# A change to a kernel

A Trainium2 kernel in Tile for eight cores. Each change is traced through the code before it is run; then its result is given, and at the end why.

## The inputs

From the reference program:

~~~python
D_MODEL = 1024
BATCH = 1
SEQ = 256
DEPTH = 2
CONV_DIM = 512
CONV_WIDTH = 31
SB_HEADS = 8
SB_HEAD_DIM = 64
SB_DIM = SB_HEADS * SB_HEAD_DIM
SB_BLOCK = 128
GLA_HEADS = 4
GLA_DK = 128
GLA_DV = 128
GLA_KDIM = GLA_HEADS * GLA_DK
GLA_VDIM = GLA_HEADS * GLA_DV
GLA_GATE_RANK = 16
GLA_GATE_TAU = 16.0
GLA_CHUNK = 64
N_BRANCH = 3
IN_SIZES = (2 * CONV_DIM, 3 * SB_DIM, GLA_KDIM, GLA_KDIM, GLA_VDIM, GLA_VDIM, GLA_GATE_RANK, N_BRANCH * D_MODEL)
IN_COLS = 2 * CONV_DIM + 3 * SB_DIM + 2 * GLA_KDIM + 2 * GLA_VDIM + GLA_GATE_RANK + N_BRANCH * D_MODEL
D_FF = 2816
N_EXPERTS = 8
TOP_K = 2
D_FF_EXPERT = 3584
N_ADA = 6
EPS = 1e-6
kernel_name = 'hybrid_gated_conv_stickbreak_gla_moe'
_drawn_inputs = setup_float32
def setup_float32(seed: int = 0) -> dict:
    key = jax.random.key(0)
    ks = iter(jax.random.split(key, 40))
    def nrm(shape, scale):
        return jax.random.normal(next(ks), shape, jnp.float32) * scale
    def gain(shape):
        return 1.0 + nrm(shape, 0.02)
    L = DEPTH
    ND = (DEPTH + 1) // 2
    NM = DEPTH // 2
    return {
        'x': nrm((BATCH, SEQ, D_MODEL), 1.0),
        'c': nrm((BATCH, D_MODEL), 1.0),
        'ada_w': nrm((L, D_MODEL, N_ADA * D_MODEL), 0.5 * D_MODEL ** -0.5),
        'ada_b': nrm((L, N_ADA * D_MODEL), 0.02),
        'mix_pre_g': gain((L, D_MODEL)),
        'mix_post_g': gain((L, D_MODEL)),
        'ffn_pre_g': gain((L, D_MODEL)),
        'ffn_post_g': gain((L, D_MODEL)),
        'w_in': nrm((L, D_MODEL, IN_COLS), D_MODEL ** -0.5),
        'gla_a2': nrm((L, GLA_GATE_RANK, GLA_KDIM), GLA_GATE_RANK ** -0.5),
        'gla_a_b': nrm((L, GLA_KDIM), 0.02),
        'conv_dw': nrm((L, CONV_WIDTH, CONV_DIM), CONV_WIDTH ** -0.5),
        'conv_dw_b': nrm((L, CONV_DIM), 0.02),
        'conv_ln_g': gain((L, CONV_DIM)),
        'conv_ln_b': nrm((L, CONV_DIM), 0.02),
        'gla_norm_g': gain((L, GLA_VDIM)),
        'w_conv_out': nrm((L, CONV_DIM, D_MODEL), CONV_DIM ** -0.5),
        'w_sb_out': nrm((L, SB_DIM, D_MODEL), SB_DIM ** -0.5),
        'w_gla_out': nrm((L, GLA_VDIM, D_MODEL), GLA_VDIM ** -0.5),
        'w_o': nrm((L, D_MODEL, D_MODEL), D_MODEL ** -0.5),
        'ffn_w_gate': nrm((ND, D_MODEL, D_FF), D_MODEL ** -0.5),
        'ffn_w_up': nrm((ND, D_MODEL, D_FF), D_MODEL ** -0.5),
        'ffn_w_down': nrm((ND, D_FF, D_MODEL), D_FF ** -0.5),
        'router_w': nrm((NM, D_MODEL, N_EXPERTS), D_MODEL ** -0.5),
        'moe_w_gate': nrm((NM, N_EXPERTS, D_MODEL, D_FF_EXPERT), D_MODEL ** -0.5),
        'moe_w_up': nrm((NM, N_EXPERTS, D_MODEL, D_FF_EXPERT), D_MODEL ** -0.5),
        'moe_w_down': nrm((NM, N_EXPERTS, D_FF_EXPERT, D_MODEL), D_FF_EXPERT ** -0.5),
    }
def setup_float32(seed=0):
    import zlib
    import numpy as np
    out = dict(_drawn_inputs(seed))
    spreads = {}
    factors = {'mix_post_g': 2.83,
     'ffn_post_g': 4.062,
     'gla_a_b': 8.0,
     'conv_dw_b': 4.358,
     'conv_ln_g': 3.386,
     'gla_norm_g': 8.0}
    for name, (base, spread) in spreads.items():
        noise = np.random.default_rng([zlib.crc32(name.encode()), seed]).standard_normal(out[name].shape)
        drawn = base * np.exp(spread * noise) if base else spread * noise
        out[name] = __import__('jax').numpy.asarray(drawn.astype(out[name].dtype))
    for name, factor in factors.items():
        out[name] = (out[name] * factor).astype(out[name].dtype)
    return out
def setup_inputs():
    return {k: jnp.asarray(v).astype(jnp.bfloat16) for k, v in setup_float32(0).items()}
~~~

## The kernel

This version passes the check below. Parts that the changes do not touch are left out, as marked.

~~~python
from concourse import mybir
import concourse.bass as bass
F32 = mybir.dt.float32
BF = mybir.dt.bfloat16
H16 = mybir.dt.float16
AF = mybir.ActivationFunctionType
OP = mybir.AluOpType
AXL = mybir.AxisListType
AX = ("core_a", "core_b", "hbm")
HD = ("core_a", "core_b")
G8 = [list(range(8))]
EPS = 1e-6
def input_shard_spec():
    return {
        "ada_w": (None, None, AX),
        "ada_b": (None, AX),
        "gla_a2": (None, None, HD),
        "gla_a_b": (None, HD),
        "conv_dw": (None, None, AX),
        "conv_dw_b": (None, AX),
        "conv_ln_g": (None, AX),
        "conv_ln_b": (None, AX),
# ... lines 23 to 34 left out
def bc_mid(ap, n):
    p, f = ap.shape
    return ap.unsqueeze(1).broadcast_to([p, n, f])
def bc_last(ap, n):
    p, f = ap.shape
    return ap.unsqueeze(2).broadcast_to([p, f, n])
def kernel(tc, ins, outs):
    nc = tc.nc
    V, A, P, PE = nc.vector, nc.scalar, nc.gpsimd, nc.tensor
# ... lines 44 to 53 left out
    def ps(name, dt=F32, w=512):
        return psp.tile([128, w], dt, name=name, tag="bank")
    def dyn(w, base, width, stride):
        return w[:, bass.ds(pid * stride + base, width)].rearrange("(k p) f -> p k f", p=128)
    phase = [None, []]
    dep = mybir.DependencyInfo(mybir.DependencyClass.NoSync, mybir.DependencyReason.DATA)
    def after(r, *qs):
        for q in qs:
            tc.add_manual_dep(r.ins, q.ins.name, dep, reason="order")
        return r
    def busy(n, r):
        pw = ps("warm")
        for _ in range(n):
            r = after(PE.matmul(pw[:, 0:256], lhsT=idh[:], rhs=iof[:].rearrange("p a s -> p (a s)"), start=True, stop=True), r)
        return r
    def ACT(o, i, f, **kw):
        r = A.activation(o, i, f, **kw)
        if f in (AF.Exp, AF.Ln, AF.Tanh) and phase[0] is not None:
            tc.add_manual_dep(r.ins, phase[0].ins.name, dep, reason="table phase")
            phase[1].append(r)
        return r
    def set_phase(nm):
        p = A.preload_act_table_set(nm)
        for r in phase[1]:
            tc.add_manual_dep(p.ins, r.ins.name, dep, reason="table phase")
        phase[0], phase[1] = p, []
    def sigmoid(o, x):
        V.tensor_scalar_max(o, x, -80.0)
        ACT(o, o, AF.Exp, scale=-1.0)
        ACT(o, o, AF.Ln, bias=1.0)
        ACT(o, o, AF.Exp, scale=-1.0)
    def sig_mul(o, e, x):
        V.tensor_scalar_add(e, e, 1.0)
        V.reciprocal(e, e)
        V.tensor_tensor(o, x, e, OP.mult)
    def rsqrt(o, i, eps, scale=1.0):
        ACT(o, i, AF.Ln, bias=eps, scale=scale)
        ACT(o, o, AF.Exp, scale=-0.5)
    set_phase("natural_log_exp_and_others")
    zer = cst.tile([8, 512], H16, name="zer")
    V.memset(zer[:], 0.0)
    epst = cst.tile([128, 3], F32, name="epst")
    for i, v in enumerate((EPS, 1024 * EPS, 128 * EPS)):
        V.memset(epst[:, i:i + 1], v)
    onesf = cst.tile([128, 128], F32, name="onesf")
    V.memset(onesf[:], 1.0)
    negones = wk.tile([128, 128], F32, name="negones", tag="t1k", bufs=14)
    V.memset(negones[:], -1.0)
    idf = cst.tile([128, 128], F32, name="idf")
    P.affine_select(out=idf[:], in_=onesf[:], pattern=[[-1, 128]], compare_op=OP.is_equal, fill=0.0, base=0, channel_multiplier=1)
    idb = cst.tile([128, 128], BF, name="idb")
    V.tensor_copy(idb[:], idf[:])
    idh = cst.tile([128, 128], H16, name="idh")
    consts = [V.tensor_copy(idh[:], idf[:])]
    msk = cst.tile([128, 128], F32, name="msk")
    P.affine_select(out=msk[:], in_=onesf[:], pattern=[[1, 128]], compare_op=OP.is_gt, fill=0.0, base=0, channel_multiplier=-1)
    mneg = cst.tile([128, 128], BF, name="mneg")
    V.tensor_scalar(mneg[:], msk[:], 30000.0, -30000.0, OP.mult, OP.add)
    nu = cst.tile([128, 128], F32, name="nu")
    P.affine_select(out=nu[:], in_=negones[:], pattern=[[-1, 128]], compare_op=OP.is_ge, fill=0.0, base=0, channel_multiplier=1)
    nuh = cst.tile([128, 128], H16, name="nuh")
    consts.append(V.tensor_copy(nuh[:], nu[:]))
    noh = cst.tile([128, 128], H16, name="noh")
    V.memset(noh[:], -1.0)
    mg = cst.tile([128, 128], F32, name="mg")
    P.affine_select(out=mg[:], in_=onesf[:], pattern=[[1, 128]], compare_op=OP.is_ge, fill=0.0, base=0, channel_multiplier=-1)
    P.memset(mg[0:64, 64:128], 0.0)
    mgb = cst.tile([8, 8], BF, name="mgb")
    V.tensor_copy(mgb[:], mg[0:8, 0:8])
    smk = cst.tile([128, 256], F32, name="smk")
    V.memset(smk[:], 1.0)
    V.memset(smk[:].rearrange("p (n c) -> p n c", n=4)[:, :, 0:1], 0.0)
    sel = cst.tile([128, 2], F32, name="sel")
# ... lines 127 to 129 left out
    sel8 = cst.tile([128, 8, 2], F32, name="sel8")
# ... lines 131 to 133 left out
    selt = cst.tile([16, 128], F32, name="selt")
    consts.append(V.tensor_copy(selt[:], pst[0:16, 0:128]))
    ioi = cst.tile([128, 129], mybir.dt.int32, name="ioi")
    P.iota(ioi[:, 0:128], pattern=[[1, 128]], base=1, channel_multiplier=0)
    P.iota(ioi[:, 128:129], pattern=[[0, 1]], base=1, channel_multiplier=1)
    iof = cst.tile([128, 2, 128], H16, name="iof")
    V.tensor_copy(iof[:, 0, :], ioi[:, 0:128])
    V.tensor_scalar_add(iof[:, 1, :], iof[:, 0, :], 128.0)
    iop = cst.tile([128, 4], F32, name="iop")
# ... lines 143 to 145 left out
    onesh = cst.tile([8, 128], H16, name="onesh")
    V.memset(onesh[:], 1.0)
    rowsA = cst.tile([20, 128], BF, name="rowsA")
    nc.sync.dma_start(out=rowsA[0:8, :], in_=ins["c"].rearrange("o (k p) -> (o k) p", p=128))
    nc.scalar.dma_start(out=rowsA[8:20, :], in_=ins["ada_b"].rearrange("l (k p) -> (l k) p", p=128))
    xt = wk.tile([128, 2, 1024], BF, name="xt", tag="pt")
    for j in range(2):
        nc.sync.dma_start(out=xt[:, j, :], in_=ins["x"][0, 128 * j:128 * j + 128, :])
    xo = wk.tile([32, 1024], BF, name="xo", tag="pr2")
    rows = cst.tile([64, 128], BF, name="rows")
    rows2 = cst.tile([72, 128], BF, name="rows2")
# ... lines 157 to 159 left out
    rows3 = cst.tile([2, 128], BF, name="rows3")
    a2b = cst.tile([16, 2, 128], BF, name="a2b")
    P.dma_start(out=rows3[:], in_=ins["gla_a_b"][:, :])
    for i, n in enumerate(["mix_pre_g", "mix_post_g", "ffn_pre_g", "ffn_post_g"]):
        P.dma_start(out=rows[16 * i:16 * i + 16, :], in_=ins[n].rearrange("l (k p) -> (l k) p", p=128))
    P.dma_start(out=a2b[:], in_=ins["gla_a2"].rearrange("l r c -> r l c"))
    rwb = cst.tile([128, 8, 8], BF, name="rwb")
    def small_loads():
        nc.sync.dma_start(out=xo[:], in_=ins["x"][0][bass.ds(pid * 32, 32), :])
    adaw = [None, None]
    flight, budget, gate, lastmm = [], [3.5], [None], [None]
    sync_dep = mybir.DependencyInfo(mybir.DependencyClass.Sync, mybir.DependencyReason.DATA)
    def LD(out, in_):
        r = nc.sync.dma_start(out=out, in_=in_)
        if gate[0] is not None:
            tc.add_manual_dep(r.ins, gate[0].ins.name, sync_dep, reason="load window")
        if phase[0] is not None:
            kb = 2
            for q in out.shape:
                kb *= q
            kb *= (2 if out.shape[-1] < 256 else 1) / 340e3
            i, left = len(flight) - 1, budget[0] - kb
            while i >= 0 and left >= flight[i][1]:
                left -= flight[i][1]
                i -= 1
            if i >= 0:
                tc.add_manual_dep(r.ins, flight[i][0].ins.name, sync_dep, reason="few bytes in flight")
            flight.append((r, kb))
        return r
    def block(kind):
        if kind == "a":
            return wp.tile([128, 7168], BF, name="blka", tag="blka", bufs=5)
        return wp.tile([128, 5120], BF, name="blkb", tag="blkb", bufs=4)
    def part(b, o, *dims):
        n = 1
        for q in dims:
            n *= q
        v = b[:, o:o + n]
        if len(dims) == 2:
            return v.rearrange("p (a f) -> p a f", a=dims[0])
        return v.rearrange("p (a c f) -> p a c f", a=dims[0], c=dims[1])
    def load_ada(l):
        adaw[l] = part(block("a"), 0, 8, 768)
        src = ins["ada_w"][l].rearrange("(k p) f -> p k f", p=128)
        for h in range(2):
            LD(adaw[l][:, 4 * h:4 * h + 4, :], src[:, 4 * h:4 * h + 4, :])
    W = [dict(), dict()]
    def load_mixer(l):
# ... lines 208 to 212 left out
        def mk(nm, shape):
            if nm in ("wlr", "wo"):
                return wp.tile(shape, BF, name=nm, tag=nm, bufs=1)
            n = 1
            for q in shape[1:]:
                n *= q
            w = "b" if nm in ("wgt", "wco", "wsg") else "a"
            d["n" + w] += n
            return part(d[w], d["n" + w] - n, *shape[1:])
# ... lines 222 to 225 left out
    def load_mixer_lr(l):
        w, d, mk = ins["w_in"][l], W[l], W[l]["mk"]
        d["lr"] = mk("wlr", [128, 8, 80])
        LD(d["lr"][:, :, 0:64], dyn(w, 4096, 64, 64))
        LD(d["lr"][:, :, 64:80], w[:, 4608:4624].rearrange("(k p) f -> p k f", p=128))
    def load_mixer_k(l):
        w, d, hd, mk = ins["w_in"][l], W[l], pid // 2, W[l]["mk"]
        d["qk"] = mk("wqk", [128, 8, 128])
        LD(d["qk"][:, :, 0:64], dyn(w, 1024, 64, 64))
        LD(d["qk"][:, :, 64:128], dyn(w, 1536, 64, 64))
        d["gk"] = mk("wgk", [128, 8, 128])
        LD(d["gk"][:], w[:, bass.ds(hd * 128 + 3072, 128)].rearrange("(k p) f -> p k f", p=128))
        d["gq"] = mk("wgq", [128, 8, 128])
        LD(d["gq"][:], w[:, bass.ds(hd * 128 + 2560, 128)].rearrange("(k p) f -> p k f", p=128))
    def load_mixer_v(l):
        w, d, hd, mk = ins["w_in"][l], W[l], pid // 2, W[l]["mk"]
        d["v"] = mk("wv", [128, 8, 192])
        LD(d["v"][:, :, 0:64], dyn(w, 2048, 64, 64))
        LD(d["v"][:, :, 64:128], dyn(w, 3584, 64, 64))
        oth = hd * 256 + 64 - pid * 64
        LD(d["v"][:, :, 128:192], w[:, bass.ds(nc.snap(oth + 3584, min_val=3584, max_val=4032), 64)].rearrange("(k p) f -> p k f", p=128))
    def load_gates(l, cs=(0, 1, 2)):
        w, d = ins["w_in"][l], W[l]
        if 0 in cs:
            d["gt"] = d["mk"]("wgt", [128, 8, 3, 128])
        for c in cs:
            LD(d["gt"][:, :, c, :], dyn(w, 4624 + 1024 * c, 128, 128))
    def load_outs(l, parts=(0, 1)):
        d = W[l]
        if 0 not in parts:
            d["o"] = d["mk"]("wo", [128, 8, 128])
            LD(d["o"][:], ins["w_o"][l].rearrange("(k p) f -> p k f", p=128))
            return
        d["co"] = d["mk"]("wco", [128, 8, 128])
        src = ins["w_conv_out"][l].rearrange("(r c) f -> c r f", c=64)
        LD(d["co"][0:64], src)
        d["sg"] = d["mk"]("wsg", [128, 8, 128])
        LD(d["sg"][0:64], ins["w_sb_out"][l].rearrange("(r c) f -> c r f", c=64))
        LD(d["sg"][64:128], ins["w_gla_out"][l].rearrange("(r c) f -> c r f", c=64))
        if 1 not in parts:
            return
        d["o"] = d["mk"]("wo", [128, 8, 128])
        LD(d["o"][:], ins["w_o"][l].rearrange("(k p) f -> p k f", p=128))
    def load_ffn(n):
        d = W[0]
        if n == "gate":
            d["fa"] = block("a")
        if n != "down":
            d[n] = part(d["fa"], 2816 * (n == "up"), 8, 352)
            LD(d[n][:], ins["ffn_w_" + n][0].rearrange("(k p) f -> p k f", p=128))
            return
        d["down"] = part(block("b"), 0, 3, 1024)
        wd = ins["ffn_w_down"][0]
        LD(d["down"][:, 0:2, :], wd[0:256].rearrange("(k p) f -> p k f", p=128))
        LD(d["down"][0:96, 2, :], wd[256:352])
    MOE = []
    def load_gu(e, b=None, halves=(0, 1)):
        if 0 in halves:
            gu = part(block("a") if b is None else b, 0, 8, 896)
        else:
            gu = GU[e]
        one = e if isinstance(e, int) else bass.ds(e, 1)
        flat = lambda w: w if isinstance(e, int) else w.rearrange("o k f -> (o k) f")
        sg = flat(ins["moe_w_gate"][0, one]).rearrange("(k p) f -> p k f", p=128)
        su = flat(ins["moe_w_up"][0, one]).rearrange("(k p) f -> p k f", p=128)
        for h in halves:
            ks = slice(4 * h, 4 * h + 4)
            LD(gu[:, ks, 0:448], sg[:, ks, :])
            LD(gu[:, ks, 448:896], su[:, ks, :])
        if isinstance(e, int):
            GU[e] = gu
        return gu
    def load_dn(e, ps_=(0, 1)):
        dn = part(block("b"), 0, 4, 1024) if not isinstance(e, int) or DN[e] is None else DN[e]
        wd = ins["moe_w_down"][0, e] if isinstance(e, int) else ins["moe_w_down"][0, bass.ds(e, 1)].rearrange("o k f -> (o k) f")
        if 1 in ps_:
            (V if isinstance(e, int) and e in (1, 2) else P).memset(dn[64:128, 3, :], 0.0)
        w = 512 if isinstance(e, int) and e == 7 else 1024
        for c in range(0, 1024, w):
            cs = slice(c, c + w)
            if 0 in ps_:
                LD(dn[:, 0:2, cs], wd[0:256, cs].rearrange("(k p) f -> p k f", p=128))
            if 1 in ps_:
                LD(dn[:, 2, cs], wd[256:384, cs])
                LD(dn[0:64, 3, cs], wd[384:448, cs])
        if isinstance(e, int):
            DN[e] = dn
        return dn
    GU, DN = [None] * 8, [None] * 8
    load_ada(0)
# ... lines 316 to 318 left out
    vec = cst.tile([128, 84], F32, name="vec")
# ... lines 320 to 324 left out
    ce = cst.tile([128, 8], F32, name="ce")
    ce_i = ACT(ce[:], cT, AF.Exp, scale=-1.0)
    cond = cst.tile([128, 8], F32, name="cond")
    sig_mul(cond[:], ce[:], cT)
    chl = cst.tile([128, 8, 2], H16, name="chl")
    V.tensor_copy(chl[:, :, 0], cond[:])
    chl_i = V.tensor_tensor(chl[:, :, 1], cond[:], chl[:, :, 0], OP.subtract)
    def gather(ev, mine, pattern, kind="repeat"):
        with tc.collective(replica_groups=G8, shared_outs=[ev], sems=1) as cc:
            (r,) = cc.sems
            inc = cc.remote_dma_broadcast_einops(ev, mine, remote_sem=r, **{kind: pattern})
            cc.wait_inc(r, inc, acquire=[ev])
    def gather2(ev, mine, pattern, kind="repeat"):
        with tc.collective(replica_groups=G8, shared_outs=list(ev), sems=len(ev)) as cc:
            inc = [cc.remote_dma_broadcast_einops(e, m, remote_sem=q, **{kind: pattern}) for e, m, q in zip(ev, mine, cc.sems)]
            for e, i, q in zip(ev, inc, cc.sems):
                cc.wait_inc(q, i, acquire=[e])
    a2f = cst.tile([16, 2, 128], F32, name="a2f")
    def late_vectors():
# ... lines 344 to 347 left out
        vec2 = cst.tile([128, 72], F32, name="vec2")
        V.tensor_copy(vec2[:], prt2[:, 0:72])
        hvec2 = cst.tile([128, 72], F32, name="hvec2")
        hv_i.append(V.tensor_scalar_mul(hvec2[:], vec2[:], 0.5))
        gng = cst.tile([128, 2], F32, name="gng")
# ... lines 353 to 358 left out
    MOD = [None, None]
    def ada(l):
# ... lines 361 to 366 left out
        m0 = wk.tile([128, 6], F32, name=f"m0_{l}")
# ... lines 368 to 372 left out
        mod = cst.tile([128, 8, 6], F32, name=f"mod{l}")
        gather(mod[:], m0[:], "R p f -> S p R f")
        MOD[l] = mod
    def modulations(l):
# ... lines 377 to 382 left out
        for nm, sc, gi in (("am", 8, 0), ("af", 32, 2)):
            t = cst.tile([128, 8], F32, name=f"{nm}{l}")
            ADA0.append(V.scalar_tensor_tensor(t[:], m[:, sc:sc + 8], 1.0, g(gi), OP.add, OP.mult))
            d[nm] = t[:]
            t2 = cst.tile([128, 8], F32, name=f"{nm}x{l}")
            later += [ADA0[-1], V.tensor_scalar_mul(t2[:], t[:], 32.0)]
            d[nm + "32"] = t2[:]
        for nm, sc, gi in (("gm", 16, 1), ("gf", 40, 3)):
            t = cst.tile([128, 8], F32, name=f"{nm}{l}")
# ... lines 392 to 395 left out
    DG = []
    def build_dg(l):
        dg = cst.tile([128, 31, 128], BF, name="dg", tag="dg")
        for j in range(0, 31, 4):
            n = min(4, 31 - j)
            (V if l == 0 and j >= 20 else P).tensor_tensor(dg[:, j:j + n, :], bc_mid(idf[:], n), bc_last(hvec2[:, 31 * l + j:31 * l + j + n], 128), OP.mult)
        DG.append(dg)
    ss = wk.tile([128, 2], F32, name="ss")
    xq = wk.tile([128, 2, 1024], F32, name="xq", tag="big")
    rs0 = wk.tile([128, 2], F32, name="rs0")
# ... lines 406 to 408 left out
    rsd = wk.tile([128, 2, 128], F32, name="rsd", tag="t1k", bufs=14)
    rhl = wk.tile([128, 2, 2, 128], H16, name="rhl")
# ... lines 411 to 419 left out
    hT = wk.tile([128, 2, 8, 4, 32], H16, name="hT", tag="hT", bufs=2)
# ... lines 421 to 423 left out
    X = cst.tile([128, 8, 32], F32, name="X")
# ... lines 425 to 446 left out
    def sub_norm(y, gp, a32, sh, l, nm):
        v = wk.tile([128, 4, 8, 32], F32, name="nv", tag="big")
        sr = wk.tile([128, 5, 32], F32, name="sr", tag="sr")
        def fold(c, i, q):
            return V.reduce_sum(sr[:, c], v[:, i, q].rearrange("p k t -> p t k"), axis=AXL.X)
        def total(dst, a, b):
            return PE.matmul(dst[:, 0:32 * (b - a)], lhsT=onesf[:], rhs=sr[:, a:b].rearrange("p i t -> p (i t)"), start=True, stop=True)
        r = P.tensor_tensor(v[:, 3], X[:], X[:], OP.mult)
        if nm != "f0":
            tc.add_manual_dep(r.ins, hc_i[0].ins.name, dep, reason="behind the rows")
        X2 = wk.tile([128, 8, 32], F32, name="X2", tag="X2")
        P.tensor_scalar_mul(X2[:], X[:], 2.0)
        Xa = wk.tile([128, 8, 32], F32, name="Xa", tag="Xa")
# ... lines 460 to 463 left out
        sX = wk.tile([128, 32], F32, name="sX", tag="sX")
        A.copy(sX[:], pX[:, 0:32])
        yg = wk.tile([128, 8, 32], F32, name="yg", tag="t1", bufs=2)
# ... lines 467 to 484 left out
        rs = wk.tile([128, 32], F32, name="rs", tag="rs", bufs=2)
        rq = wk.tile([128, 32], F32, name="rq", tag="rq")
        xa = wk.tile([128, 8, 32], F32, name="xa", tag="t1", bufs=2)
        P.tensor_tensor(xa[:], yg[:], bc_last(a32, 32), OP.mult)
        lg = wk.tile([128, 32], F32, name="lg", tag="lg")
# ... lines 490 to 492 left out
        s2 = wk.tile([128, 32], F32, name="s2", tag="rs2", bufs=2)
        s3 = wk.tile([128, 32], F32, name="s3", tag="rs3", bufs=2)
# ... lines 495 to 499 left out
        rs2 = wk.tile([128, 32], F32, name="rs2", tag="rs", bufs=2)
# ... lines 501 to 505 left out
        ho = cst.tile([128, 256], H16, name="ho", tag="ho", bufs=2)
# ... lines 507 to 512 left out
        h32 = cst.tile([128, 8, 32], F32, name="h32", tag="h32")
        V.tensor_tensor(h32[:], xa[:], bc_last(sh, 32), OP.add)
        return h32, ho
    def gather_h(hp):
        ho = hp[1]
        hh = wk.tile([128, 2, 8, 4, 32], H16, name="hT", tag="hT", bufs=2)
        gather2([hh[:, i].rearrange("p r k t -> p r (k t)") for i in range(2)], [ho[:, 128 * i:128 * i + 128] for i in range(2)], "R p f -> S p R f")
        return hh
    def mixer(l, hT):
        d = W[l]
        def proj(name, wt, M):
            pt = ps(name)
            pv = pt[0:M, 0:256].rearrange("p (r t) -> p r t", r=8)
            for k in range(8):
                lastmm[0] = PE.matmul(pv, lhsT=wt[:, k, :], rhs=hT[:, k // 4, :, k % 4, :], start=(k == 0), stop=(k == 7))
            return pt
        def wt(nm, shape, dt=F32, bufs=1):
            n = 1
            for q in shape[1:]:
                n *= q
            sh = {"hc": "pt", "me": "pr2"}.get(nm)
            if sh:
                return wk.tile(shape, dt, name=nm, tag=sh)
            if dt == F32 and n <= 256:
                return wk.tile(shape, dt, name=nm, tag="t1k", bufs=14)
            return wk.tile(shape, dt, name=nm, tag=nm, bufs=bufs)
        set_phase("exp_and_others")
        plr = proj(f"plr{l}", d["lr"], 80)
        if l:
            load_gu(1)
            load_dn(0)
        glr = wt("glr", [16, 256])
        A.copy(glr[:], plr[64:80, 0:256])
        tl = wt("tl", [64, 256])
        ACT(tl[:], plr[0:64, 0:256], AF.Tanh, scale=0.5)
        pag = proj(f"pag{l}", d["ag"], 128)
        tg = wt("tg", [64, 256])
        ACT(tg[:], pag[64:128, 0:256], AF.Tanh, scale=0.5)
        set_phase("natural_log_exp_and_others")
        Y = wt("Y", [128, 158], H16)
# ... lines 553 to 572 left out
        qT = wt("qT", [64, 256], H16)
        A.mul(qT[:], pqk[0:64, 0:256], 0.125)
        kT = wt("kT", [64, 256], H16)
# ... lines 576 to 581 left out
        c1 = wk.tile([128, 2, 128], F32, name="c1", tag="c1")
# ... lines 583 to 587 left out
        def zz(dst, stop):
            PE.matmul(dst[:, 0:256], lhsT=kT[:, 0:128], rhs=qT[:], start=True, stop=stop)
        zz(pz, True)
        PE.matmul(pz[:, 256:384], lhsT=kT[:, 128:256], rhs=qT[:, 128:256], start=True, stop=True)
        pgk = proj(f"pgk{l}", d["gk"], 128)
        ki = wt("ki", [128, 256])
# ... lines 594 to 600 left out
        r = V.tensor_copy(st[:], pst[0:2, 0:256])
        gate[0] = r
        if l == 0:
            budget[0] = 6.0
            load_ada(1)
            LD(rwb[:], in_=ins["router_w"][0].rearrange("(k p) e -> p k e", p=128))
        else:
            load_gu(2)
            load_dn(1, (0,))
        ste = wt("ste", [16, 256])
        gather(ste[:], st[:], "R p f -> S (R p) f")
        za = wt("za", [128, 384])
        after(ACT(za[:], pz[:, 0:384], AF.Abs), c1_i)
        ACT(za[:], za[:], AF.Exp, scale=-1.0)
        ACT(za[:], za[:], AF.Ln, bias=1.0)
        pgq = proj(f"pgq{l}", d["gq"], 128)
# ... lines 617 to 622 left out
        ket = wt("ket", [128, 2, 128])
# ... lines 624 to 626 left out
        nlf = nl[:].rearrange("p a t -> p (a t)")
# ... lines 628 to 638 left out
        sc = wt("sc", [128, 2, 128])
        V.tensor_tensor(sc[:], psc[:, 0:256].rearrange("p (j c) -> p j c", j=2), bc_mid(mg[:], 2), OP.mult)
        pvv = [ps(f"pvv{l}{j}") for j in range(2)]
        vs = wt("vs", [128, 2, 192])
        pb = ps(f"pb{l}")
        for j in range(2):
            for k in range(8):
                r = PE.matmul(pvv[j][:, 0:192], lhsT=hc[:, k, 128 * j:128 * j + 128], rhs=d["v"][:, k, :], start=(k == 0), stop=(k == 7))
                if j and not k:
                    after(r, pb_i)
            A.copy(vs[:, j, :], pvv[j][:, 0:192])
            if not j:
                pb_i = after(PE.matmul(pb[:, 0:256], lhsT=selt[:], rhs=ste[:], start=True, stop=True), r)
        dd = wt("dd", [128, 128])
        V.scalar_tensor_tensor(dd[:], pb[:, 0:128], -1.0 / 512, c1[:, 0, :], OP.mult, OP.add)
        msq = wt("msq", [128, 128])
        ACT(msq[:], pb[:, 0:128], AF.Square, scale=1.0 / 512)
        V.scalar_tensor_tensor(msq[:], pb[:, 128:256], 1.0 / 512, msq[:], OP.mult, OP.subtract)
        V.tensor_scalar_max(msq[:], msq[:], 0.0)
        rsqrt(msq[:], msq[:], epst[:, 0:1])
        V.scalar_tensor_tensor(dd[:], dd[:], vec2[:, 64 + l:65 + l], msq[:], OP.mult, OP.mult)
        le = wt("le", [128, 128])
        le_i = V.tensor_scalar(le[:], dd[:], vec2[:, 66 + l:67 + l], -80.0, OP.add, OP.max)
        ACT(le[:], le[:], AF.Exp, scale=-1.0)
        ACT(le[:], le[:], AF.Ln, bias=1.0)
        ACT(le[:], le[:], AF.Exp, scale=-1.0)
        pgs_ = [None] * 3
        def gate_mm(c, ks=range(8), behind=None):
            if 0 in ks:
                pgs_[c] = ps(f"pg{l}{c}")
            pv = pgs_[c][:, 0:256].rearrange("p (r t) -> p r t", r=8)
            for k in ks:
                r = PE.matmul(pv, lhsT=d["gt"][:, k, c, :], rhs=hT[:, k // 4, :, k % 4, :], start=(k == 0), stop=(k == 7))
                if behind is not None:
                    after(r, behind)
        gate_mm(0, range(3))
        S = []
        pda, pdb = ps(f"pda{l}"), ps(f"pdb{l}")
        pds = [pda[:, 0:128], pdb[:, 0:128], pda[:, 128:256]]
        for n in range(3):
            p0 = 64 * (n % 2)
            PE.matmul(pds[n], lhsT=ket[p0:p0 + 64, n // 2, :], rhs=vs[p0:p0 + 64, n // 2, 64:192], start=True, stop=True)
        for n in range(3):
            s = wt(f"S{n}", [128, 128])
            if n == 0:
                V.tensor_copy(s[:], pds[0])
            else:
                S_i = V.scalar_tensor_tensor(s[:], S[-1][:], ebp[:, 64 * n + 63:64 * n + 64], pds[n], OP.mult, OP.add)
            S.append(s)
        pp = ps(f"pp{l}")
        zz(pp, False)
        PE.matmul(pp[:, 0:128], lhsT=idb[:], rhs=mneg[:], start=False, stop=False)
        PE.matmul(pp[:, 0:256], lhsT=nuh[:], rhs=nlf[:, 0:256], start=False, stop=False)
        PE.matmul(pp[:, 128:256], lhsT=noh[:], rhs=nlf[:, 256:384], start=False, stop=True)
        pp2 = ps(f"pp2{l}")
        PE.matmul(pp2[:, 0:128], lhsT=kT[:, 128:256], rhs=qT[:, 128:256], start=True, stop=False)
        PE.matmul(pp2[:, 0:128], lhsT=idb[:], rhs=mneg[:], start=False, stop=False)
        PE.matmul(pp2[:, 0:128], lhsT=nuh[:], rhs=nlf[:, 256:384], start=False, stop=True)
        att = wt("att", [128, 384], H16)
        ACT(att[:, 0:256], pp[:, 0:256], AF.Exp)
        ACT(att[:, 256:384], pp2[:, 0:128], AF.Exp)
        osq = wt("osq", [128, 256])
        ors = wt("ors", [64, 256])
        ot = wt("ot", [64, 256])
        po = [ps(f"po{l}{j}") for j in range(2)]
        for j in range(2):
            PE.matmul(po[j][:, 0:128], lhsT=vs[:, j, 64:192], rhs=sc[:, j, :], start=True, stop=False)
        for n in range(1, 4):
            c0 = 64 * (n % 2)
            po_i = PE.matmul(po[n // 2][:, c0:c0 + 64], lhsT=S[n - 1][:], rhs=qd[:, 64 * n:64 * n + 64], start=False, stop=(n % 2 == 1))
        vsb = wt("vsb", [128, 2, 64], H16)
        V.tensor_copy(vsb[:], vs[:, :, 0:64])
        pso = ps(f"pso{l}")
        after(PE.matmul(pso[0:64, 0:256], lhsT=vsb[:, 0, :], rhs=att[:, 0:256], start=True, stop=False), po_i)
        PE.matmul(pso[0:64, 128:256], lhsT=vsb[:, 1, :], rhs=att[:, 256:384], start=False, stop=True)
        payc = wt("payc", [64, 256], H16)
        for h in range(2):
            hs = slice(64 * h, 64 * h + 64)
            r = after(V.scalar_tensor_tensor(payc[:, 128 * h:128 * h + 128], dd[hs], vec2[hs, 66 + l:67 + l], le[hs], OP.add, OP.mult), S_i)
        after(V.tensor_copy(pay[0:64, 0:256], pso[0:64, 0:256]), r)
        for j in range(2):
            cs = slice(128 * j, 128 * j + 128)
            ACT(osq[:, cs], po[j][:, 0:128], AF.Square)
            pon = ps(f"pon{l}{j}")
            pon_i = PE.matmul(pon[0:64, 0:128], lhsT=onesf[:, 0:64], rhs=osq[:, cs], start=True, stop=True)
            V.scalar_tensor_tensor(ot[:, cs], po[j][0:64, 0:128], gng[0:64, l:l + 1], sgg[:, cs], OP.mult, OP.mult)
            rsqrt(ors[:, cs], pon[0:64, 0:128], epst[0:64, 2:3])
            gate[0] = V.tensor_tensor(pay[64:128, cs], ot[:, cs], ors[:, cs], OP.mult)
        evc = wk.tile([64, 8, 256], H16, name="evc", tag="evc")
        ev = wk.tile([128, 2, 8, 128], H16, name="ev", tag="ev")
        gather2([evc[:], ev[:, 0], ev[:, 1]], [payc[:], pay[:, 0:128], pay[:, 128:256]], "R p f -> S p R f")
        if l == 0:
            load_ffn("gate")
        else:
            load_dn(2, (0,))
        set_phase("exp_and_others")
        eg3 = [wt(f"eg{c}", [128, 256]) for c in range(3)]
        for c in range(3):
            gate_mm(c, range(0 if c else 3, 8), pon_i)
            ACT(eg3[c][:], pgs_[c][:, 0:256], AF.Tanh, scale=0.5)
        set_phase("natural_log_exp_and_others")
        pco = ps(f"pco{l}")
        pyb, pyg = [[ps(f"{n}{l}{h}") for h in range(2)] for n in ("pyb", "pyg")]
        for r in range(8):
            fl = dict(start=(r == 0), stop=(r == 7))
            PE.matmul(pco[:, 0:256], lhsT=d["co"][0:64, r, :], rhs=evc[:, r, :], **fl)
        ma = wt("ma", [128, 256])
        V.scalar_tensor_tensor(ma[:], eg3[0][:], 1.0, pco[:, 0:256], OP.add, OP.mult)
        mb = wt("mb", [128, 256])
        mc = wt("mc", [128, 256])
        m16 = wt("m16", [128, 256], H16)
        for h in range(2):
            cs = slice(128 * h, 128 * h + 128)
            for r in range(8):
                fl = dict(start=(r == 0), stop=(r == 7))
                PE.matmul(pyb[h][:, 0:128], lhsT=d["sg"][0:64, r, :], rhs=ev[0:64, h, r, :], **fl)
                r_ = PE.matmul(pyg[h][:, 0:128], lhsT=d["sg"][64:128, r, :], rhs=ev[64:128, h, r, :], **fl)
            V.scalar_tensor_tensor(mb[:, cs], eg3[1][:, cs], 1.0, pyb[h][:, 0:128], OP.add, OP.mult)
            V.scalar_tensor_tensor(mc[:, cs], eg3[2][:, cs], 1.0, pyg[h][:, 0:128], OP.add, OP.mult)
            V.tensor_add(mb[:, cs], mb[:, cs], ma[:, cs])
            late[0] = V.tensor_add(m16[:, cs], mb[:, cs], mc[:, cs])
        me = wt("me", [128, 2, 8, 128], H16)
        py = [ps(f"py{l}{i}") for i in range(2)]
# ... lines 762 to 768 left out
        else:
            load_dn(1, (1,))
        gather2([me[:, i] for i in range(2)], [m16[:, 128 * i:128 * i + 128] for i in range(2)], "R p f -> S p R f")
        yo = wt("yo", [128, 8, 32])
        for i in range(2):
            for r in range(8):
                lastmm[0] = PE.matmul(py[i][:, 0:128], lhsT=d["o"][:, r, :], rhs=me[:, i, r, :], start=(r == 0), stop=(r == 7))
            gate[0] = A.mul(yo[:, 4 * i:4 * i + 4, :], py[i][:, 0:128].rearrange("p (s t) -> p s t", s=4), 0.5)
        ye = wt("ye", [128, 8, 32])
        gather(ye[:], yo[:], "R p S f -> S p R f", kind="rearrange")
# ... lines 779 to 782 left out
        else:
            load_gu(3)
            load_dn(2, (1,))
            load_dn(3, (0,))
        return ye
    def evac(pt, banks):
        for k in range(8):
            src = banks[k // 2][:, 256 * (k % 2):256 * (k % 2) + 256].rearrange("p (s t) -> p s t", s=8)
            if k % 2:
                gate[0] = V.tensor_scalar_mul(pt[:, :, k, :], src, 0.5)
            else:
                A.mul(pt[:, :, k, :], src, 0.5)
    def exchange(pt, nm):
        pr = wk.tile([128, 2, 8, 128], H16, name="pr", tag="pr2")
        last = lastmm[0]
        gather2([pr[:, i] for i in range(2)], [pt[:, :, 4 * i:4 * i + 4, :].rearrange("p s k t -> p s (k t)") for i in range(2)], "R p S f -> S p R f", kind="rearrange")
        acc = [ps(f"acc_{nm}{i}") for i in range(2)]
        for _ in range(10):
            PE.matmul(acc[0][:, 0:256], lhsT=idh[:], rhs=pt[:, 7], start=True, stop=True)
        for i in range(2):
            for r in range(8):
                lastmm[0] = PE.matmul(acc[i][:, 0:128], lhsT=idh[:], rhs=pr[:, i, r, :], start=(r == 0), stop=(r == 7))
        lastmm[0] = last
        return [a[:, 0:128].rearrange("p (k t) -> p k t", k=4) for a in acc]
    def ffn(hT):
        d = W[0]
        set_phase("exp_and_others")
        act = wk.tile([128, 3, 256], H16, name="act", tag="hs", bufs=2)
        for i, M in enumerate((128, 128, 96)):
            pg, pu = ps(f"fg{i}"), ps(f"fu{i}")
            for pt, wn in ((pg, "gate"), (pu, "up")):
                pv = pt[0:M, 0:256].rearrange("p (r t) -> p r t", r=8)
                for k in range(8):
                    lastmm[0] = PE.matmul(pv, lhsT=d[wn][:, k, 128 * i:128 * i + M], rhs=hT[:, k // 4, :, k % 4, :], start=(k == 0), stop=(k == 7))
            if i == 0:
                load_mixer_k(1)
# ... lines 819 to 821 left out
            e = wk.tile([128, 256], F32, name="fe", tag="th", bufs=2)
            ACT(e[0:M], pg[0:M, 0:256], AF.Tanh, scale=0.5)
            V.scalar_tensor_tensor(e[0:M], e[0:M], 1.0, pg[0:M, 0:256], OP.add, OP.mult)
            late[0] = V.tensor_tensor(act[0:M, i, :], e[0:M], pu[0:M, 0:256], OP.mult)
        banks = [ps(f"fd{b}") for b in range(4)]
        for m in range(8):
            dst = banks[m // 2][:, 256 * (m % 2):256 * (m % 2) + 256]
            for i, M in enumerate((128, 128, 96)):
                lastmm[0] = PE.matmul(dst, lhsT=d["down"][0:M, i, 128 * m:128 * m + 128], rhs=act[0:M, i, :], start=(i == 0), stop=(i == 2))
        pt = wk.tile([128, 8, 8, 32], H16, name="pt", tag="pt", bufs=1)
        evac(pt, banks)
# ... lines 833 to 837 left out
    def route(hl, ho, idle):
# ... lines 839 to 845 left out
        mx = wk.tile([32, 8], F32, name="mx")
        V.max(mx[:], pl[0:32, 0:8])
        nm1 = wk.tile([32, 1], F32, name="nm1")
        V.tensor_scalar_mul(nm1[:], mx[:, 0:1], -1.0)
        ex = wk.tile([32, 8], F32, name="ex")
        ACT(ex[:], pl[0:32, 0:8], AF.Exp, bias=nm1[:])
        cmb = wk.tile([32, 8], F32, name="cmb")
        den = wk.tile([32, 1], F32, name="den")
        gate[0] = V.scalar_tensor_tensor(cmb[:], pl[0:32, 0:8], mx[:, 1:2], ex[:], OP.is_ge, OP.mult, accum_out=den[:])
# ... lines 855 to 858 left out
        ct = wk.tile([8, 32], F32, name="ct")
        ct_i = V.tensor_copy(ct[:], pct[0:8, 0:32])
        return ct, ct_i
    def token_rows(ho, nm, tag):
        hr = wk.tile([32, 1024], H16, name=nm, tag=tag, bufs=1 + (tag == "th"))
        pr_ = [ps(f"{nm}_ps{i}", H16, 1024) for i in range(2)]
        for k in range(8):
            PE.transpose(pr_[k // 4][0:32, 128 * (k % 4):128 * (k % 4) + 128], ho[:, 32 * k:32 * k + 32], idh[:])
        A.copy(hr[:, 0:512], pr_[0][0:32, 0:512])
        lastmm[0] = V.tensor_copy(hr[:, 512:1024], pr_[1][0:32, 0:512])
        return hr
    def share_rows(hr, nm):
        htok = wk.tile([128, 2, 1024], H16, name=nm, tag="hT", bufs=2)
        with tc.collective(replica_groups=G8, shared_outs=[htok[:]], sems=1) as cc:
            (r,) = cc.sems
            inc = 0
            for j in range(2):
                inc += cc.remote_dma_broadcast_einops(htok[:, j, :], hr[16 * j:16 * j + 16, :], remote_sem=r, repeat="R p f -> S (R p) f")
            cc.wait_inc(r, inc, acquire=[htok[:]])
        return htok
    def moe(h32, ho):
        ET = mybir.EngineType
        INR = "counts are clamped to 1..128, and the offsets are sums of counts of 512 places"
        I32 = mybir.dt.int32
        ys = wk.tile([128, 8, 640], H16, name="ys", tag="ys")
        P.memset(ys[:], 0.0)
        acts = [wk.tile([128, 4, 128], BF, name=f"mact{i}") for i in range(2)]
        for a in acts:
            V.memset(a[64:128, 3, :], 0.0)
        hl = wk.tile([128, 8, 32], H16, name="hl")
        V.tensor_tensor(hl[:], h32[:], ho[:].rearrange("p (k t) -> p k t", k=8), OP.subtract)
        hr = token_rows(ho, "hr", "th")
        htok = wk.tile([128, 2, 1024], H16, name="htok", tag="hT", bufs=2)
        call = wk.tile([8, 8, 32], F32, name="call")
        pgs = [ps(f"mpg{i}") for i in range(2)]
        pus = [ps(f"mpu{i}") for i in range(2)]
        def zero(r, *ts):
            for t in ts:
                after(PE.matmul(t[:], lhsT=zer[:, 0:128], rhs=zer[:], start=True, stop=True), r)
# ... lines 898 to 905 left out
        def behind(r):
            tc.add_manual_dep(r.ins, ct_i.ins.name, dep, reason="behind the routing")
        xh = wk.tile([128, 256], H16, name="xh")
# ... lines 909 to 911 left out
        gow = wk.tile([128, 1], F32, name="gow")
        behind(V.tensor_scalar_mul(gow[:], MOD[1]["gf"][:, bass.ds(pid, 1)], 1.0 / 32))
        nhalf = wk.tile([128, 2], F32, name="nhalf")
        P.memset(nhalf[:], -0.5)
        gdi = wk.tile([128, 128], F32, name="gdi", tag="th", bufs=2)
# ... lines 917 to 919 left out
        gpr = wk.tile([128, 128], F32, name="gpr")
# ... lines 921 to 923 left out
        mk_ = wk.tile([8, 256], BF, name="mk_")
        V.tensor_single_scalar(mk_[:], callf, 0.0, op=OP.is_gt)
        budget[0] = 7.0
        gate[0] = ct_i
        load_gu(4)
        load_dn(3, (1,))
        load_gu(5, wk.tile([128, 7168], BF, name="gu5", tag="gu5"))
        prk = ps("prk")
        PE.matmul(prk[0:8, 0:256], lhsT=mgb[:], rhs=mk_[:], start=True, stop=True)
        rk = wk.tile([8, 256], F32, name="rk")
        A.copy(rk[:], prk[0:8, 0:256])
        cum = wk.tile([8, 256], F32, name="cum")
        V.tensor_tensor_scan(cum[:], onesf[0:8, 0:1].broadcast_to([8, 256]), mk_[:], 0.0, OP.mult, OP.add)
        posp = wk.tile([8, 2, 8, 16], F32, name="posp")
# ... lines 938 to 943 left out
        posT = wk.tile([128, 16], F32, name="posT")
        V.tensor_copy(posT[:], pt_[:, 0:16])
        nn = wk.tile([8, 2], F32, name="nn")
# ... lines 947 to 951 left out
        ofs = wk.tile([8, 4], F32, name="ofs")
# ... lines 953 to 958 left out
        ints = wk.tile([1, 25], I32, name="ints")
# ... lines 960 to 963 left out
        gs_ = wk.tile([8, 256], F32, name="gs_")
# ... lines 965 to 967 left out
        r4 = wk.tile([8, 4, 256], H16, name="r4")
        G = wk.tile([128, 2, 8, 128], BF, name="G")
        Sc = wk.tile([128, 4, 256], H16, name="Sc")
        bc = wk.tile([128, 2, 512], H16, name="bc")
        shp = [None] * 8
        def mm(out, lhsT, rhs, e, dyn_, **kw):
            if not dyn_:
                return PE.matmul(out, lhsT=lhsT, rhs=rhs, **kw)
            reg, mv_ = shp[e]
            r = PE.matmul(out.shape_from_register(reg), lhsT=lhsT, rhs=rhs.shape_from_register(reg), **kw)
            tc.add_manual_dep(r.ins, mv_.ins.name, dep, reason="token count of the expert")
            return r
        def make_G(e, b):
            for j in range(2):
                r = V.tensor_scalar(G[:, j, e, :], iof[:, b, :], posT[:, 8 * j + e:8 * j + e + 1], None, OP.is_equal)
                if e:
                    tc.add_manual_dep(r.ins, ints_i.ins.name, dep, reason="behind the counts")
        def pick(e, phs, dyn_):
            hs = wk.tile([128, 8, 128], BF, name="hs", tag="hs", bufs=2)
            for h in range(2):
                ph = phs[h]
                for k in range(4):
                    for j in range(2):
                        c0 = 512 * h + 128 * k
                        lastmm[0] = mm(ph[:, 128 * k:128 * k + 128], htok[:, j, c0:c0 + 128], G[:, j, e, :], e, dyn_, start=(j == 0), stop=(j == 1))
                dst = hs[:, 4 * h:4 * h + 4, :].rearrange("p k s -> p (k s)")
                A.copy(dst, ph[:])
            return hs
        act_i = [None]
        def gate_up(e, gu, hs, pg, pu, dyn_):
# ... lines 998 to 1001 left out
            th = wk.tile([128, 512], F32, name="th", tag="th", bufs=2)
# ... lines 1003 to 1008 left out
            return act
        def down(e, dn, act, pds, off, dyn_):
            for h in range(2):
                pd = pds[h]
# ... lines 1013 to 1024 left out
        pds = [ps(f"mpd{i}") for i in range(2)]
# ... lines 1026 to 1028 left out
        for c in range(2):
            mc = wk.tile([8, 256], F32, name="mc_", tag="mc_", bufs=2)
# ... lines 1031 to 1036 left out
        one = PE.to_reg(1)
# ... lines 1038 to 1069 left out
        for b in range(4):
            s2_ = wk.tile([128, 256], H16, name="s2_", bufs=2)
# ... lines 1072 to 1088 left out
        recv = wk.tile([128, 4, 8, 128], H16, name="recv", tag="gu5")
        pyt = [ps("pyt0"), ps("pyt1")]
        yt = wk.tile([128, 4, 128], H16, name="yt")
# ... lines 1092 to 1103 left out
        mine = wk.tile([128, 130], F32, name="mine")
        mih = mine[:, 0:128].bitcast(H16)
        junk = wk.tile([128, 2, 128], F32, name="junk", tag="th", bufs=2)
# ... lines 1107 to 1109 left out
        fe = wk.tile([128, 9, 130], F32, name="fe_", tag="ys")
        P.memset(fe[:, 8, 128:130], EPS)
        gather(fe[:, 0:8, :], mine[:], "R p f -> S p R f")
        s2 = wk.tile([128, 2], F32, name="ls2")
        V.reduce_sum(s2[:], fe[:, :, 128:130].rearrange("p r c -> p c r"), axis=AXL.X)
        P.tensor_tensor(s2[:], s2[:], nhalf[:], OP.pow)
        fo = wk.tile([128, 2, 8, 128], BF, name="fo")
        fo1 = wk.tile([128, 8, 128], H16, name="fo1", tag="hs", bufs=2)
# ... lines 1118 to 1144 left out
~~~

## The check

Each version is built for the chip and then run in the instruction-level simulator with its race detector on. The run must end, and the outputs must be finite and agree with the reference within bounds. A version can fail by a data race, a semaphore race, a deadlock, NaN or inf, wrong values, a read of memory that it has not written, or a refusal by the build. The simulator fills memory that was never written with NaN and refuses most reads of bytes that still belong to an earlier tile. Tile gives a tile its slot at its first write; tiles of one tag take their slots in the order in which the code first writes them, while other ready work may be reordered; a deadlock over slots is found when the kernel is built.

## Change 1, to the kernel above

~~~diff
--- before.py
+++ after.py
@@ -167,7 +167,7 @@
     def small_loads():
         nc.sync.dma_start(out=xo[:], in_=ins["x"][0][bass.ds(pid * 32, 32), :])
     adaw = [None, None]
-    flight, budget, gate, lastmm = [], [3.5], [None], [None]
+    flight, budget, gate, lastmm = [], [6.0], [None], [None]
     sync_dep = mybir.DependencyInfo(mybir.DependencyClass.Sync, mybir.DependencyReason.DATA)
     def LD(out, in_):
         r = nc.sync.dma_start(out=out, in_=in_)
@@ -295,11 +295,11 @@
         if isinstance(e, int):
             GU[e] = gu
         return gu
-    def load_dn(e, ps_=(0, 1)):
+    def load_dn(e, ps_=(0, 1, 2)):
         dn = part(block("b"), 0, 4, 1024) if not isinstance(e, int) or DN[e] is None else DN[e]
         wd = ins["moe_w_down"][0, e] if isinstance(e, int) else ins["moe_w_down"][0, bass.ds(e, 1)].rearrange("o k f -> (o k) f")
-        if 1 in ps_:
-            (V if isinstance(e, int) and e in (1, 2) else P).memset(dn[64:128, 3, :], 0.0)
+        if 2 in ps_:
+            (V if isinstance(e, int) and e == 2 else P).memset(dn[64:128, 3, :], 0.0)
         w = 512 if isinstance(e, int) and e == 7 else 1024
         for c in range(0, 1024, w):
             cs = slice(c, c + w)
@@ -541,6 +541,7 @@
         if l:
             load_gu(1)
             load_dn(0)
+            load_dn(1, (2,))
         glr = wt("glr", [16, 256])
         A.copy(glr[:], plr[64:80, 0:256])
         tl = wt("tl", [64, 256])
@@ -601,9 +602,7 @@
         r = V.tensor_copy(st[:], pst[0:2, 0:256])
         gate[0] = r
         if l == 0:
-            budget[0] = 6.0
             load_ada(1)
-            LD(rwb[:], in_=ins["router_w"][0].rearrange("(k p) e -> p k e", p=128))
         else:
             load_gu(2)
             load_dn(1, (0,))
@@ -662,19 +661,20 @@
         ACT(le[:], le[:], AF.Exp, scale=-1.0)
         ACT(le[:], le[:], AF.Ln, bias=1.0)
         ACT(le[:], le[:], AF.Exp, scale=-1.0)
-        pgs_ = [None] * 3
-        def gate_mm(c, ks=range(8), behind=None):
-            if 0 in ks:
-                pgs_[c] = ps(f"pg{l}{c}")
-            pv = pgs_[c][:, 0:256].rearrange("p (r t) -> p r t", r=8)
-            for k in ks:
+        pga = ps(f"pga{l}")
+        pgb = ps(f"pgb{l}")
+        def gate_mm(a, b, behind=None):
+            for i in range(a, b):
+                c, k = i // 8, i % 8
+                pv = (pga, pga, pgb)[c][:, 256 * (c % 2):256 * (c % 2) + 256].rearrange("p (r t) -> p r t", r=8)
                 r = PE.matmul(pv, lhsT=d["gt"][:, k, c, :], rhs=hT[:, k // 4, :, k % 4, :], start=(k == 0), stop=(k == 7))
                 if behind is not None:
                     after(r, behind)
-        gate_mm(0, range(3))
+            return r
+        gate_mm(0, 4)
         S = []
-        pda, pdb = ps(f"pda{l}"), ps(f"pdb{l}")
-        pds = [pda[:, 0:128], pdb[:, 0:128], pda[:, 128:256]]
+        pda = ps(f"pda{l}")
+        pds = [pda[:, 128 * n:128 * n + 128] for n in range(3)]
         for n in range(3):
             p0 = 64 * (n % 2)
             PE.matmul(pds[n], lhsT=ket[p0:p0 + 64, n // 2, :], rhs=vs[p0:p0 + 64, n // 2, 64:192], start=True, stop=True)
@@ -690,25 +690,25 @@
         PE.matmul(pp[:, 0:128], lhsT=idb[:], rhs=mneg[:], start=False, stop=False)
         PE.matmul(pp[:, 0:256], lhsT=nuh[:], rhs=nlf[:, 0:256], start=False, stop=False)
         PE.matmul(pp[:, 128:256], lhsT=noh[:], rhs=nlf[:, 256:384], start=False, stop=True)
-        pp2 = ps(f"pp2{l}")
-        PE.matmul(pp2[:, 0:128], lhsT=kT[:, 128:256], rhs=qT[:, 128:256], start=True, stop=False)
-        PE.matmul(pp2[:, 0:128], lhsT=idb[:], rhs=mneg[:], start=False, stop=False)
-        PE.matmul(pp2[:, 0:128], lhsT=nuh[:], rhs=nlf[:, 256:384], start=False, stop=True)
+        pp2 = pp[:, 256:384]
+        PE.matmul(pp2, lhsT=kT[:, 128:256], rhs=qT[:, 128:256], start=True, stop=False)
+        PE.matmul(pp2, lhsT=idb[:], rhs=mneg[:], start=False, stop=False)
+        PE.matmul(pp2, lhsT=nuh[:], rhs=nlf[:, 256:384], start=False, stop=True)
         att = wt("att", [128, 384], H16)
-        ACT(att[:, 0:256], pp[:, 0:256], AF.Exp)
-        ACT(att[:, 256:384], pp2[:, 0:128], AF.Exp)
+        ACT(att[:], pp[:, 0:384], AF.Exp)
         osq = wt("osq", [128, 256])
         ors = wt("ors", [64, 256])
         ot = wt("ot", [64, 256])
         po = [ps(f"po{l}{j}") for j in range(2)]
+        pso, pon = ps(f"pso{l}"), ps(f"pon{l}")
         for j in range(2):
-            PE.matmul(po[j][:, 0:128], lhsT=vs[:, j, 64:192], rhs=sc[:, j, :], start=True, stop=False)
+            po_i = PE.matmul(po[j][:, 0:128], lhsT=vs[:, j, 64:192], rhs=sc[:, j, :], start=True, stop=False)
         for n in range(1, 4):
             c0 = 64 * (n % 2)
+            gate_mm((0, 4, 10, 12)[n], (0, 10, 12, 14)[n], po_i)
             po_i = PE.matmul(po[n // 2][:, c0:c0 + 64], lhsT=S[n - 1][:], rhs=qd[:, 64 * n:64 * n + 64], start=False, stop=(n % 2 == 1))
         vsb = wt("vsb", [128, 2, 64], H16)
         V.tensor_copy(vsb[:], vs[:, :, 0:64])
-        pso = ps(f"pso{l}")
         after(PE.matmul(pso[0:64, 0:256], lhsT=vsb[:, 0, :], rhs=att[:, 0:256], start=True, stop=False), po_i)
         PE.matmul(pso[0:64, 128:256], lhsT=vsb[:, 1, :], rhs=att[:, 256:384], start=False, stop=True)
         payc = wt("payc", [64, 256], H16)
@@ -719,10 +719,9 @@
         for j in range(2):
             cs = slice(128 * j, 128 * j + 128)
             ACT(osq[:, cs], po[j][:, 0:128], AF.Square)
-            pon = ps(f"pon{l}{j}")
-            pon_i = PE.matmul(pon[0:64, 0:128], lhsT=onesf[:, 0:64], rhs=osq[:, cs], start=True, stop=True)
+            pon_i = PE.matmul(pon[0:64, cs], lhsT=onesf[:, 0:64], rhs=osq[:, cs], start=True, stop=True)
             V.scalar_tensor_tensor(ot[:, cs], po[j][0:64, 0:128], gng[0:64, l:l + 1], sgg[:, cs], OP.mult, OP.mult)
-            rsqrt(ors[:, cs], pon[0:64, 0:128], epst[0:64, 2:3])
+            rsqrt(ors[:, cs], pon[0:64, cs], epst[0:64, 2:3])
             gate[0] = V.tensor_tensor(pay[64:128, cs], ot[:, cs], ors[:, cs], OP.mult)
         evc = wk.tile([64, 8, 256], H16, name="evc", tag="evc")
         ev = wk.tile([128, 2, 8, 128], H16, name="ev", tag="ev")
@@ -730,12 +729,14 @@
         if l == 0:
             load_ffn("gate")
         else:
-            load_dn(2, (0,))
+            load_dn(2, (0, 2))
         set_phase("exp_and_others")
-        eg3 = [wt(f"eg{c}", [128, 256]) for c in range(3)]
-        for c in range(3):
-            gate_mm(c, range(0 if c else 3, 8), pon_i)
-            ACT(eg3[c][:], pgs_[c][:, 0:256], AF.Tanh, scale=0.5)
+        gate_mm(14, 24, pon_i)
+        eg = wt("eg", [128, 512])
+        ACT(eg[:], pga[:], AF.Tanh, scale=0.5)
+        eg2 = wt("eg2", [128, 256])
+        ACT(eg2[:], pgb[:, 0:256], AF.Tanh, scale=0.5)
+        eg3 = [eg[:, 0:256], eg[:, 256:512], eg2[:]]
         set_phase("natural_log_exp_and_others")
         pco = ps(f"pco{l}")
         pyb, pyg = [[ps(f"{n}{l}{h}") for h in range(2)] for n in ("pyb", "pyg")]
@@ -743,7 +744,7 @@
             fl = dict(start=(r == 0), stop=(r == 7))
             PE.matmul(pco[:, 0:256], lhsT=d["co"][0:64, r, :], rhs=evc[:, r, :], **fl)
         ma = wt("ma", [128, 256])
-        V.scalar_tensor_tensor(ma[:], eg3[0][:], 1.0, pco[:, 0:256], OP.add, OP.mult)
+        V.scalar_tensor_tensor(ma[:], eg3[0], 1.0, pco[:, 0:256], OP.add, OP.mult)
         mb = wt("mb", [128, 256])
         mc = wt("mc", [128, 256])
         m16 = wt("m16", [128, 256], H16)
@@ -783,7 +784,7 @@
         else:
             load_gu(3)
             load_dn(2, (1,))
-            load_dn(3, (0,))
+            load_dn(3, (0, 2))
         return ye
     def evac(pt, banks):
         for k in range(8):
@@ -819,6 +820,7 @@
                 load_mixer_v(1)
                 load_gates(1)
                 load_outs(1, (0,))
+                LD(rwb[:], in_=ins["router_w"][0].rearrange("(k p) e -> p k e", p=128))
             e = wk.tile([128, 256], F32, name="fe", tag="th", bufs=2)
             ACT(e[0:M], pg[0:M, 0:256], AF.Tanh, scale=0.5)
             V.scalar_tensor_tensor(e[0:M], e[0:M], 1.0, pg[0:M, 0:256], OP.add, OP.mult)
~~~

### Trace

1. The diff in order.
 - `budget` starts at 6.0, and the later `budget[0] = 6.0` goes: load throttling.
 - `load_dn` gets part 2 for the memset of `dn[64:128, 3, :]`; only e == 2 stays on V. Tag `blkb`.
 - `load_dn(1, (2,))` is added early in mixer 1. Calls for e = 2 and 3 gain part 2.
 - The load of `rwb` moves from mixer 0 to `ffn`.
 - `gate_mm` counts 0..23 over `pga` (c = 0, 1) and `pgb` (c = 2).
 - `pds` becomes three column ranges of one bank `pda`; `pdb` goes.
 - `pp2` becomes `pp[:, 256:384]`, and one Exp reads 384 columns.
 - `pso` and one `pon` are named earlier; `pon` holds both halves.
 - Gate matmuls are interleaved with the `po` groups.
 - `eg` (512 wide, own tag) and `eg2` replace three tiles; `ma` drops a `[:]`.

2. Throttling. In `LD`, a larger `budget[0]` makes `left` last longer, so the dependency points at an older load or at none. It always points backwards in `flight`, so these edges alone form no cycle. The destination tiles still carry their own waits.

3. `load_dn` parts. Is any memset lost or any buffer renamed? e = 0 uses the default, so all parts run. e = 1: `(2,)` creates `DN[1]`, `(0,)` and `(1,)` reuse it. e = 2: `(0, 2)`, then `(1,)`. e = 3: `(0, 2)`, then `(1,)` in `moe`. Rows 64..127 of k = 3 are zeroed once each, and the loads write `dn[0:64, 3, cs]`, which is disjoint. Calls for e = 4 to 7 are in left-out lines and are not guessed at.

4. Slots of `blkb` (four). From the printed calls the order of first writes is W[0]'s block, `down`, W[1]'s block, `DN[0]`, `DN[1]`, `DN[2]`, `DN[3]`, with `load_mixer` partly unseen. `DN[1]` would take W[0]'s slot, whose last readers are layer 0's gate and out projections, done before mixer 1. `DN[3]` waits for W[1]'s block; its readers `d["co"]`, `d["sg"]`, `d["gt"]` precede the call. The order of first writes is unchanged, only earlier.

5. `rwb`. Who writes it before it is read? The new `LD(rwb[:], ...)` runs at i == 0 of `ffn`; the router belongs to `moe`, after mixer 1. The shape is the same `[128, 8, 8]`. The reader itself is in a left-out part of `route`.

6. Gate index coverage. `gate_mm(0, 4)`; then n = 1 gives (4, 10), n = 2 (10, 12), n = 3 (12, 14), and finally (14, 24). That is 0..23 once each. i = 3 is c 0, k 3; i = 10 is c 1, k 2; i = 23 is c 2, k 7. Group c 0 stops at i = 7, and group c 1 starts at i = 8 in the same bank. Does the start clear a live group's bits? The Trainium skill's PSUM page says `first_mm` clears bits over the whole 2 KiB bank, not data; the c 0 sum is complete by then, and the c 1 group later accumulates only on its own columns. MATMULs run in program order on TensorE, so this holds in queue order. All these have K = 128, so they occupy every row group.

7. `pp`. Its 0:256 groups end with the `noh` matmul, `stop=True`; only then does `pp2` start in columns 256:384. No later matmul accumulates onto 0:256. `kT` has 64 rows starting at partition 0, and the neighbours in the bank use rows 0..127, so these overlap in row group 0 and do not run as separate row tiles. The Exp reads columns 0..383, all written.

8. `pda`. The lines are `pds = [pda[:, 128 * n:128 * n + 128] for n in range(3)]` and, in the loop, `p0 = 64 * (n % 2)` with `lhsT=ket[p0:p0 + 64, n // 2, :]`, `rhs=vs[p0:p0 + 64, n // 2, 64:192]`.
 - n = 0: p0 = 0, rows 0..63 of the array, output columns 0:128, bytes 0..511 of the bank.
 - n = 1: p0 = 64, rows 64..127, output columns 128:256, same bank, same partitions 0..127.
 - n = 2: p0 = 0, rows 0..63, columns 256:384.
 Is the shared bank harmless because the columns differ? Before the change n = 0 and 2 (row tile 0) wrote `pda`, and n = 1 (row tile 64) wrote `pdb`. That split kept the row tiles in separate banks.

9. What would order n = 0 against n = 1? Both read the j = 0 half of `ket` and of `vs`, so n = 1 has no fresh operand to wait for. They are adjacent in the program with disjoint outputs; no `after` stands between them, and it would be only a NoSync edge. Tile gives two TensorE instructions queue order only, which is not enough across row tiles. The skill's TensorE page says matmuls whose row groups differ run concurrently, with starts about 4 ns apart; in-order completion does not remove that overlap.

10. Consequence. The skill's PSUM page says different row tiles cannot access one PSUM bank at the same time, that software must ensure it, and that two such writes into one bank × quadrant raise the collision error, at 4 or more fp32 columns per matmul. Here each has 128 columns over all four quadrants. n = 1 against n = 2 is a second such pair, though n = 2 may wait for the later `vs` half. By contrast `pyb` and `pyg`, with rows 0..63 and 64..127, still have separate banks.

11. `pon` and `pso`. `pon[0:64, cs]` is written in two halves by K = 128 matmuls; each has start and stop, so nothing accumulates over a cleared bit. The ScalarE read of half 0 and the TensorE write of half 1 touch one bank of one tile, and Tile serialises two engines there.

12. Bank slots. Around the gates the first writes run `pga`, `pda`, `pp`, `po` twice, `pso`, `pon`, `pgb`. Each earlier tile's reader can finish without `pgb`: `S` releases `pda`, `att` releases `pp`. `pga` waits for gate i = 15, which precedes `pgb`'s first write at i = 16. No cycle shows; the pool's depth is in a left-out line.

13. `eg` and `eg2`. `pga[:]` is 512 fp32, one bank, fully written by c 0 and c 1. `pgb[:, 0:256]` is fully written. `eg` takes a new 2 KiB tag; the total cannot be formed. `eg3[c][:, cs]` slices access patterns correctly.

14. Weighing. The budget, load and gate changes close on printed lines. The merged `pda` does not: two row tiles write one bank back to back with no wait, in mixer 0 already, independent of how the rest is scheduled. It is expected to be reported as a PSUM bank conflict before any output is compared. The remaining doubt is whether some unseen ordering separates the pair.

Verdict before the run: it fails with a data race (chance of passing: 7 in 100).

### Result

The version failed with a data race.

~~~text
concourse.bass_interp.WorkerRaceCondition: Worker process crashed during simulation: 1 (exit code 1), 2 (exit code 1), 3 (exit code 1), 4 (exit code 1), 5 (exit code 1), 6 (exit code 1), 7 (exit code 1), 8 (exit code 1)
Worker 1 raised bass_rust.PsumBankConflict: PSUM bank conflict (core 0): PE WRITE(pda0_696) and the earlier PE WRITE(pda0_696) both use PSUM bank 7, partitions 0-31, and nothing orders them: the earlier instruction is PE instruction #439 and engine PE is only synchronized with PE instructions through #413. PSUM collision: two Tensor Engine matmuls from different row tiles (stationary operands at SBUF partitions 0 and 64, tiling mode 64x128) write the same PSUM bank quadrant (partitions 0-127 and 0-127) without ordering. The PE array runs different row tiles of one tiling mode concurrently; on  [cut]
Prior Instruction I-697 :  PE Matmult wait:S[Activation_88]>=26 out=[dt.float32@pda0_696_set:[[512, 128], [1, 128]]] in=[dt.float32@vs_655_set+64:[[384, 64], [1, 128]], dt.float32@ket_635_set:[[256, 64], [1, 128]]] start_tensor_calc=True stop_tensor_calc=True tile_size=(64, 128) tile_position=(0, 0)  layer=timed_kernel
Current Instruction I-698 :  PE Matmult out=[dt.float32@pda0_696_set+128:[[512, 128], [1, 128]]] in=[dt.float32@vs_655_set+24640:[[384, 64], [1, 128]], dt.float32@ket_635_set+16384:[[256, 64], [1, 128]]] start_tensor_calc=True stop_tensor_calc=True tile_size=(64, 128) tile_position=(64, 0)  update:S[PE_88]+=6 layer=timed_kernel
Prior Instruction Traceback:
File "kernel.py", line 1130, in kernel
y = mixer(0, hT)
File "kernel.py", line 680, in mixer
PE.matmul(pds[n], lhsT=ket[p0:p0 + 64, n // 2, :], rhs=vs[p0:p0 + 64, n // 2, 64:192], start=True, stop=True)
~~~

## Trying a fix

Steps 8 to 10 found this: I-697 (n = 0, SBUF partition 0) and I-698 (n = 1, partition 64) both write `pda0_696`, PSUM bank 7, unordered. The repair can give row tile 64 its own bank; restoring `pdb` also separates n = 1 from n = 2.

~~~diff
--- before.py
+++ after.py
@@ -674,6 +674,6 @@
         gate_mm(0, 4)
         S = []
-        pda = ps(f"pda{l}")
-        pds = [pda[:, 128 * n:128 * n + 128] for n in range(3)]
+        pda, pdb = ps(f"pda{l}"), ps(f"pdb{l}")
+        pds = [pda[:, 0:128], pdb[:, 0:128], pda[:, 128:256]]
         for n in range(3):
             p0 = 64 * (n % 2)
~~~

n = 0 and n = 2 share row tile 0 and `pda`; n = 1 alone writes `pdb`, so no bank receives both row tiles. One more bank slot is used while `pga` stays live, but `S` releases both tiles without needing a later one, so no slot cycle shows. The remaining risks are faults hidden until now: the start of `pp2` inside the bank of `pp`, and `load_dn` calls in left-out lines. Chance of passing: 84 in 100.

The patched version passed the check.

The run confirms that the patched version builds, ends and agrees with the reference; it was not run on a chip. The patch cures the fault, since n = 1 again writes a bank that neither n = 0 nor n = 2 writes. It gives up the part of the change that merged `pda` and `pdb`, and one bank slot with it. A bank of its own was not the only possible repair: a real wait between writes of different row tiles would also separate them. Nothing in the run tests alone the forecast's account of the slots.

## Why change 1 failed

The deciding rule is in the message and on the Trainium skill's PSUM page: different row tiles of one tiling mode may not write one bank quadrant unordered, disjoint columns or not. Issue order on PE does not separate them. Before the change the separate tile `pdb` protected these lines, because two live tiles never share a bank.

A chip would be harmed: the page reports error 1004 for such pairs at 4 or more fp32 columns, and these write 128. This kernel on a chip: not run.

The trace in hindsight. The forecast was right, and steps 8 to 10 decided it. Step 12's point about `pga` stands on the printed lines: `ACT(eg[:], pga[:], ...)`, the read that frees `pga`, is written after `gate_mm(14, 24, pon_i)`, but its data are complete at gate i = 15 and it needs nothing from `pgb`. The result settles step 14's doubt about an unseen ordering. Steps 3 to 5 and 12 leaned in part on left-out lines. The n = 1 against n = 2 pair of step 10 is not in the message; the patched version does not have it, since n = 1 writes `pdb`.

To carry over. When PSUM tiles are merged into one bank, check the start partition and depth of each matmul's stationary operand: writes from different row tiles of one tiling mode that would meet in one bank quadrant need separate banks, a real wait or an explicit drain, even at disjoint columns.
